# A change to a kernel

A Trainium2 kernel in raw Bass. Each change is traced through the code before it is run; then its result is given, and at the end why.

## The inputs

From the reference program:

~~~python
D_MODEL = 1024
BATCH = 1
SEQ = 512
DEPTH = 1
CONV_CH = D_MODEL
CONV_WIDTH = 31
N_HEADS = 16
HEAD_DIM = 64
ATTN_DIM = N_HEADS * HEAD_DIM
DILATION_GROUPS = ((128, 1), (512, 4), (2048, 16))
ATTN_BLOCK = 128
D_FF = 2816
FFN_CONV_WIDTH = 3
EPS = 1e-6
SPLITS = (2 * CONV_CH, 2 * CONV_CH + ATTN_DIM, 2 * CONV_CH + 2 * ATTN_DIM, 2 * CONV_CH + 3 * ATTN_DIM)
IN_COLS = 2 * CONV_CH + 3 * ATTN_DIM + 2 * D_MODEL
DEPTH_2 = 2
CHUNK = 64
Q_BLOCK = 128
N_MIXERS = 3
HEAD_DIM_2 = D_MODEL // N_HEADS
INNER = N_HEADS * HEAD_DIM_2
IDX_HEADS = 8
IDX_DIM = 64
TOPK_MAX = 256
DIFF_HEADS = N_HEADS // 2
DIFF_DIM = HEAD_DIM_2
ROPE_THETA = 10000.0
LN_EPS = 1e-5
RMS_EPS = 1e-5
ALPHA = (2.0 * DEPTH_2) ** 0.25
BETA = (8.0 * DEPTH_2) ** -0.25
A_IN = 4 * INNER + IDX_HEADS * IDX_DIM + IDX_HEADS + IDX_DIM
B_IN = 4 * INNER
C_IN = 4 * INNER
_drawn_inputs = setup_inputs
def setup_inputs(seed=0):
    out = dict(first_inputs(seed))
    for name, value in second_inputs(seed + 1).items():
        if name != "x":
            out[name + "_2"] = value
    return out
def setup_inputs(seed=0):
    import zlib
    import numpy as np
    out = dict(_drawn_inputs(seed))
    spreads = {}
    factors = {'gate_b': 8.0, 'conv_b': 3.847, 'q_norm_g': 3.914, 'k_norm_g': 3.407, 'ffn_conv_b': 3.867}
    for name, (base, spread) in spreads.items():
        noise = np.random.default_rng([zlib.crc32(name.encode()), seed]).standard_normal(out[name].shape)
        drawn = base * np.exp(spread * noise) if base else spread * noise
        out[name] = __import__('jax').numpy.asarray(drawn.astype(out[name].dtype))
    for name, factor in factors.items():
        out[name] = (out[name] * factor).astype(out[name].dtype)
    return out
~~~

## The kernel

This version passes the check below. Parts that the changes do not touch are left out, as marked.

~~~python
from contextlib import ExitStack
import concourse.bass as bass
import numpy as np
from concourse import mybir
F32 = mybir.dt.float32
F32R = mybir.dt.float32r
ALU = mybir.AluOpType
ACT = mybir.ActivationFunctionType
AX = mybir.AxisListType
P = 128
SEQ = 512
TT = SEQ // P
D = 1024
KT = D // P
HEADS = 16
HD = 64
PAIRS = HEADS // 2
CW = 31
FF = 2816
FT = FF // P
FCW = 3
IH = 8
TOPK = 128
CHUNK = 64
EPS = 1e-6
# ... lines 26 to 28 left out
SLOTS = 4
BIG = 1e30
# ... lines 31 to 46 stand in the diff
    ("up", 2 * FT), ("down", FT), ("idx", 5), ("q2", 8), ("kv2", 16), ("g2", 8), ("out_a", 8),
    ("qk_b", 2), ("v_b", 8), ("stick", 3 * PAIRS - 2), ("out_b", 8),
]
SLAB0, _n = {}, 0
for _name, _count in PHASES:
    SLAB0[_name] = _n
    _n += _count
SLABS = _n
# ... lines 55 to 61 stand in the diff
for _name, _count in TILES:
# ... lines 63 to 68 stand in the diff
for _name, _turned, _after in [("n1", 1, None), ("mix", 0, "gates"), ("n2", 1, "w_out"),
                               ("n3", 1, "up"), ("n4", 1, "g2")]:
# ... lines 71 to 75 left out
A_FILL = [[4, 2, 0, 2]] + 2 * [[2, 2, 0, 2], [2, 2, 0, 2], [1, 1, 0, 2]] + [[1, 1, 0, 2]] + [[2, 2]]
B_FILL = [[3, 1, 0, 2]] + (PAIRS - 2) * [[1, 1, 0, 2]] + [[1, 1, 0, 0]]
# ... lines 78 to 84 left out
A_QUARTERS, A_SLABS = quarters(A_FILL, 0)
B_QUARTERS, B_SLABS = quarters(B_FILL, 0)
# ... lines 87 to 95 left out
OUT_B_BANKS = (0, 1, 2, 3), (4, 5, 6, 7)
# ... lines 97 to 101 left out
CONSTS = dict(ident=P, ones=P, dist=SEQ, nlnw=SEQ, slopes=HEADS, chunk=P, nbig=2 * P,
# ... lines 103 to 111 left out
C_AT, C_W = columns(CONSTS)
S_AT, S_W = columns(SMALL)
def program(nc, x, wstream, consts, small, lnv, out):
    with ExitStack() as ctx:
        def fixed(name, shape, dt=F32):
            return ctx.enter_context(nc.sbuf_tensor(name, shape, dt))
        sems = {}
        def sem(name):
            if name not in sems:
                sems[name] = ctx.enter_context(nc.semaphore(name))
            return sems[name]
        PSUM = ctx.enter_context(nc.psum_tensor("PSUM", [P, 8, SEQ], F32))
        W_HI = fixed("W_HI", [P, SLOTS, SLAB], F32R)
        W_LO = fixed("W_LO", [P, SLOTS, SLAB], F32R)
        X_HI = fixed("X_HI", [P, KT, SEQ], F32R)
        X_LO = fixed("X_LO", [P, KT, SEQ], F32R)
        scope = ExitStack()
        def tmp(name, shape, dt=F32):
            return scope.enter_context(nc.sbuf_tensor(name, shape, dt))
        with nc.sbuf_tensor("O_HI", [P, TT, D], F32R) as O_HI:
            with nc.sbuf_tensor("O_LO", [P, TT, D], F32R) as O_LO:
                pass
        QKV = tmp("QKV", [P, 3, TT, D])
        with nc.sbuf_tensor("HEAD_BIAS", [P, 2, SEQ], F32) as HEAD_BIAS:
# ... lines 136 to 143 left out
        CONV_LO = conv.enter_context(nc.sbuf_tensor("CONV_LO", [P, KT, SEQ], F32R))
        conv.enter_context(nc.sbuf_tensor("pad", [P, KT, CW + 1], F32))
        CONV = conv.enter_context(nc.sbuf_tensor("CONV", [P, KT, SEQ], F32))
        CONV_ROOT = conv.enter_context(nc.sbuf_tensor("CONV_ROOT", [P, 2, SEQ], F32))
# ... lines 148 to 150 left out
        CONV_SQ = CONV_IN[:, :, 0:SEQ]
# ... lines 152 to 155 left out
        QK_HI = attention_buffer("QK_HI", [P, 2, 2, SEQ], F32R)
        QK_LO = attention_buffer("QK_LO", [P, 2, 2, SEQ], F32R)
# ... lines 158 to 166 left out
        GATE_TANH = attention_buffer("GATE_TANH", [P, 1, SEQ])
# ... lines 168 to 171 left out
        INDEX_Q = index_buffer("INDEX_Q", [P, TT, SEQ])
        INDEX_KW = index_buffer("INDEX_KW", [P, TT, IH + HD])
        INDEX_KW_T = index_buffer("INDEX_KW_T", [P, SEQ])
        INDEX_K = index_buffer("INDEX_K", [P, TT, P])
        INDEX_Q_T = index_buffer("INDEX_Q_T", [P, TT, SEQ])
        INDEX_K_T = index_buffer("INDEX_K_T", [P, SEQ])
# ... lines 178 to 184 left out
        def stick_buffer(name, shape, dt=F32):
            return stick.enter_context(nc.sbuf_tensor(name, shape, dt))
# ... lines 187 to 194 left out
        with nc.sbuf_tensor("NORM_GAINS", [P, 2, D], F32) as NORM_GAINS:
# ... lines 196 to 203 left out
        FFN_HI = ffn.enter_context(nc.sbuf_tensor("FFN_HI", [P, FT, SEQ], F32R))
        FFN_LO = ffn.enter_context(nc.sbuf_tensor("FFN_LO", [P, FT, SEQ], F32R))
        ffn.close()
        fixed("AREA", [P, AREA])
        GATE_A = fixed("GATE_A", [P, KT, SEQ])
        GATE_B = fixed("GATE_B", [P, KT, SEQ])
        CONST = fixed("CONST", [P, C_W])
        SMALLS = fixed("SMALLS", [P, S_W])
# ... lines 212 to 218 left out
        RESIDUAL = GATE_B[:, :, :].rearrange("p k s -> p (k s)").rearrange("p (t d) -> p t d", t=TT)
# ... lines 220 to 233 left out
        def pt_block(pt, h, qb):
            return pt[:, h, qb:4 * qb + 1:3, :]
        def pt_count(i, qb, h=1):
            return 6 * i + (1, 2, 3 + h, 5 + h)[qb]
# ... lines 238 to 243 stand in the diff
        tile_free = sem("tile_free")
        def cst(name):
            return CONST[:, C_AT[name]]
        def sml(name):
            return SMALLS[:, S_AT[name]]
        ident = cst("ident")
        st_q, st_k = qscale[:, 0:1], sml("kg")
        def need(eng, name, count):
            if not (isinstance(count, int) and count <= 0):
                eng.wait_ge(sem(name), count + CREDIT)
        def give(eng, *names):
            for name in names:
                eng.sem_inc(sem(name), CREDIT)
        def dup(ap, n):
            return ap.unsqueeze(2).to_broadcast([*ap.shape, n])
        def after(eng, name, count):
            if count > 0:
                eng.wait_ge(sem(name), count)
# ... lines 262 to 266 left out
        def _(sp):
            for t in range(TT):
                sp.dma_start(X_TOKENS[:, t, :], x[t * P:(t + 1) * P, :]).then_inc(x_in[t], 16)
# ... lines 270 to 276 stand in the diff
                    c = slice(n * D // parts, (n + 1) * D // parts)
                    sp.wait_ge(sem("normed"), TT + t + n + 1)
                    sp.dma_start(out[t * P:(t + 1) * P, c], RESIDUAL[:, t, c]).then_inc(sem("stored"), 16)
            sp.wait_ge(sem("stored"), 16 * (TT + 1))
        @block.gpsimd
        def _(pool):
            def remainder(n):
                r = n % SLOTS
                if n in ACT_NEGATED:
                    pool.wait_ge(sem("w_neg_act"), n - ACT_NEGATED.start + 1)
                else:
                    pool.wait_ge(w_hi_in[r], 16 * (n // SLOTS + 1))
                    pool.tensor_scalar(W_LO[:, r, :], W_HI[:, r, :].bitcast(F32), -1.0, 0.0, ALU.mult, ALU.add)\
                        .then_inc(w_neg, 1)
                    pool.wait_ge(w_neg, n + 1 if n < ACT_NEGATED.start else n + 1 - len(ACT_NEGATED))
# ... lines 292 to 301 stand in the diff
        def _(pe):
            def slab_ready(n):
# ... lines 304 to 315 left out
            def turn_scaled(scaled, free):
                for c in range(2):
                    if c:
                        pe.wait_ge(tile_free, free)
                    for t in range(TT):
                        if c == 0:
                            pe.wait_ge(sem("x_scaled"), scaled + t + 1)
                        for k in range(4 * c, 4 * c + 4):
                            mm = pe.transpose(PSUM[:, k, t * P:(t + 1) * P], X_TOKENS[:, t, k * P:(k + 1) * P], ident)
                            if t == TT - 1:
# ... lines 326 to 338 stand in the diff
                            pe.wait_ge(tile_free, t0 - upper if first else t0 + 4 * i + j - 3)
                        for k in range(KT):
                            w = slice(k * P, (k + 1) * P)
                            if first and j == 0:
                                ready(k)
                            mm = mm3(PSUM[:, bank, :], W_HI[:, s, w], W_LO[:, s, w], hi(k), lo(k),
                                     k == 0, k == KT - 1)
                        mm.then_inc(slab_done, 1)
                turn(0, True)
                for i in range(1, PHASE_SLABS[name] // 4):
                    turn(i, False)
            def t_half(bank, s0, kts, hi, lo, free, ready=None, tokens=None, aside=None, slabs=None):
                pe.wait_ge(tile_free, free)
                banks = bank if isinstance(bank, tuple) else range(bank, bank + TT)
                def products(n, t):
                    s = (s0 + n) % SLOTS
                    for kk in range(2):
                        k = 2 * n + kk
                        if ready and t == 0:
                            ready(k)
                        a, w = slice(t * P, (t + 1) * P), slice(kk * SEQ, (kk + 1) * SEQ)
                        lh, ll = (hi[:, t, o_part(k)], lo[:, t, o_part(k)]) if hi is O_HI else (hi[:, k, a], lo[:, k, a])
                        mm = mm3(PSUM[:, banks[t], :], lh, ll, W_HI[:, s, w], W_LO[:, s, w], k == 0, k == kts - 1)
                    return mm
                def slab(n):
                    s = (s0 + n) % SLOTS
                    slab_ready(s0 + n)
                    for kk in range(2):
                        k = 2 * n + kk
                        if ready:
                            ready(k)
                        for t in range(TT):
                            a, w = slice(t * P, (t + 1) * P), slice(kk * SEQ, (kk + 1) * SEQ)
                            lh, ll = (hi[:, t, o_part(k)], lo[:, t, o_part(k)]) if hi is O_HI else (hi[:, k, a], lo[:, k, a])
# ... lines 373 to 380 stand in the diff
                        for n in (kts // 2 - 2, kts // 2 - 1):
                            if t == 0:
                                slab_ready(s0 + n)
                            mm = products(n, t)
                            if t == TT - 1:
                                mm.then_inc(slab_done, 1)
                        if t < TT - 1:
                            mm.then_inc(sem(tokens), 1)
            def t_phase(name, ready=None, kts=KT, hi=X_HI, lo=X_LO, first_bank=0, ahead=0, tokens=None, aside=None):
# ... lines 390 to 401 stand in the diff
                    slab_ready(s0 + n)
                    pe.wait_ge(tile_free, free)
                for k in range(2 * part, 2 * part + 2):
                    w = slice(k * P, (k + 1) * P)
                    mm = mm3(PSUM[:, bank, :], W_HI[:, s, w], W_LO[:, s, w], X_HI[:, k, :], X_LO[:, k, :],
# ... lines 407 to 422 stand in the diff
                    if q == 0:
                        after(pe, f"{a}_qk_lo", 2 * i + 2)
# ... lines 425 to 432 left out
                def turn_p(i, q):
                    after(pe, f"{a}_exp", 8 * i + 2 * q + 2)
                    for h in range(2):
# ... lines 436 to 443 stand in the diff
                            after(pe, f"{a}_pt_lo", pt_count(i, 2, h))
                        at = h * (q + 1) * P if q < 2 else 0
# ... lines 446 to 448 left out
                        if q > 1 or h == 1:
                            mm.then_inc(sem(f"{a}_pturned"), 1)
# ... lines 451 to 457 stand in the diff
                    for q in range(TT):
                        mm = pe.transpose(PSUM[:, out_bank(a, i)[0], q * P:(q + 1) * P], INVERSE[:, o_part(q)], ident)
                    mm.then_inc(sem(f"{a}_iturned"), 1)
                def values(i):
# ... lines 462 to 464 left out
                    for h in range(2):
                        for kb in range(TT):
                            r = slice(4 * kb, 3 * kb + 4)
                            for part in (PT_HI, PT_LO):
                                mm = pe.matmul(PSUM[:, out_bank(a, i)[h], kb * P:], ATT_V[:, kb, h, :],
# ... lines 470 to 480 stand in the diff
                pe.wait_ge(tile_free, t0)
                for i in range(PAIRS):
# ... lines 483 to 507 left out
            def attention_out(last_scores, last_values, fill):
                s0, t0 = SLAB0["attn_out"], TILE0["attn_out"]
                def part(n, ks):
                    s = (s0 + n) % SLOTS
                    for k in ks:
                        w = slice(k * P, (k + 1) * P)
                        pe.wait_ge(sem("a_ol"), k + 1)
                        mm = mm3(PSUM[:, n, :], W_HI[:, s, w], W_LO[:, s, w], O_HI[:, :, o_part(k)], O_LO[:, :, o_part(k)],
                                 k == 0, k == KT - 1)
                    return mm
                fill(PAIRS, 0)
                last_scores()
                fill(PAIRS, 1)
                last_values()
                pe.wait_ge(sem("a_biased"), 8 * PAIRS)
                for n in range(2):
                    slab_ready(s0 + n)
                    part(n, range(KT - 1))
                for n in range(2):
                    part(n, (KT - 1,)).then_inc(slab_done, 1)
                pe.wait_ge(tile_free, t0)
                for n in range(2, KT):
                    slab_ready(s0 + n)
                    part(n, range(KT)).then_inc(slab_done, 1)
            def out_a(last_scores, last_values, fill):
                s0, t0 = SLAB0["out_a"], TILE0["out_a"]
                def ready(k):
                    pe.wait_ge(sem("b_ol"), k + 1)
                pe.wait_ge(sem("b_biased"), 8 * PAIRS)
                pe.wait_ge(sem("b_add"), 2 * PAIRS - 2)
                t_half(0, s0, KT, O_HI, O_LO, TILE0["g2"] + 1, ready, slabs=(0,))
                last_scores()
                t_half(0, s0, KT, O_HI, O_LO, TILE0["g2"] + 1, ready, slabs=(1,))
                last_values()
                t_half(0, s0, KT, O_HI, O_LO, TILE0["g2"] + 1, ready, slabs=(2, 3))
                pe.wait_ge(sem("b_add"), 2 * PAIRS)
                t_half(4, s0 + KT // 2, KT, O_HI, O_LO, t0, tokens="out_a_token")
            def stick_attention():
# ... lines 546 to 611 left out
                s0, t0 = SLAB0["out_b"], TILE0["out_b"]
                def ready(k):
# ... lines 614 to 616 left out
                free = TILE0["stick"]
# ... lines 618 to 623 left out
                pe.wait_ge(sem("c_wt_lo"), 4 * PAIRS)
                t_half(OUT_B_BANKS[1], s0 + KT // 2, KT, O_HI, O_LO, t0, tokens="out_b_token")
# ... lines 626 to 643 stand in the diff
            def turn_residual(ks, bank, ready):
                pe.wait_ge(tile_free, ready)
                for t in range(TT):
                    for k in ks:
# ... lines 648 to 658 stand in the diff
                w = slice(k * n, (k + 1) * n)
# ... lines 660 to 691 stand in the diff
                s = (SLAB0["qk_b"] + j) % SLOTS
                slab_ready(SLAB0["qk_b"] + j)
# ... lines 694 to 706 left out
        def _(act):
            def copy_x(name, scale):
                act.wait_ge(slab_done, X_FREE[name])
                for k in range(KT):
                    act.wait_ge(sem("x_turned"), X_TURNS[name] + k + 1)
                    act.activation(X_HI[:, k, :], PSUM[:, k, :], ACT.Copy,
                                   scale=scale[:, k:k + 1] if scale is not None else 1.0).then_inc(sem("x_hi"), 1)
# ... lines 714 to 723 left out
            def copy_tokens(name, j0, halves, first_bank=0):
                s0 = SLAB0[name]
                for n in halves:
                    i, c = n // 2, n % 2
                    act.wait_ge(slab_done, s0 + 4 * n + 4)
                    for t in range(TT):
                        dst = QKV[:, bass.ds(i + j0, 1), t, c * SEQ:(c + 1) * SEQ]
                        bank = (first_bank + 4 * c) % 8 + t
                        act.activation(dst, PSUM[:, bank:bank + 1, :], ACT.Copy).then_inc(tile_free, 1)
            def load_exp_table():
                act.activation(warm[:, :], zero[:, :], ACT.Exp).then_inc(sem("warmed"), 1)
            def attention(a, sq, sk, name, table, begun=None):
                s0 = SLAB0[name]
# ... lines 737 to 743 stand in the diff
                    act.activation(V_HI, QKV[:, 2, :, o_part(i)].rearrange("p t (h d) -> p t h d", d=HD), ACT.Copy)\
                        .then_inc(sem(f"{a}_v_hi"), 1)
# ... lines 746 to 756 left out
                def pt_hi(i, q, h=None):
# ... lines 758 to 760 left out
                    if h is None:
                        dst, src = pt_block(PT_HI, slice(0, 2), q), \
                            PSUM[:, TURN_BANK[q], 0:2 * n].rearrange("p (h b c) -> p h b c", h=2, c=P)
                    else:
                        dst, src = pt_block(PT_HI, h, q), PSUM[:, TURN_BANK[h], 0:n].rearrange("p (b c) -> p b c", c=P)
# ... lines 766 to 772 left out
                def inverse_t(i):
                    after(act, "a_iturned", i + 1)
                    after(act, "a_o", i)
                    act.activation(INVERSE[:, :], PSUM[:, out_bank("a", i)[0], :], ACT.Copy).then_inc(sem("a_it"), 1)
                def out_hi(i):
                    after(act, f"{a}_o", i + 1)
                    act.activation(O_HI[:, :, o_part(i)], QKV[:, 1, :, o_part(i)], ACT.Copy).then_inc(sem(f"{a}_oh"), 1)
                def gate(n):
                    act.wait_ge(slab_done, s0 + n + 1)
                    if a == "a":
                        half, tile = A_GATES[n]
                        if half:
                            act.activation(GATE_B[:, tile, :], PSUM[:, SLAB_BANK, :], ACT.Tanh, scale=0.5,
                                           bias=half_gate_b[:, KT + tile:KT + tile + 1]).then_inc(tile_free, 1)
                        else:
                            after(act, "a_gated", tile)
                            act.activation(GATE_TANH[:, 0, :], PSUM[:, SLAB_BANK, :], ACT.Tanh, scale=0.5,
# ... lines 790 to 796 stand in the diff
                qk_hi(0, 0)
                qk_hi(0, 1)
# ... lines 799 to 872 left out
            def conv_square(k):
                act.wait_ge(sem("conv_step"), 2 * CW * (k // 2 + 1))
                act.activation(CONV_SQ[:, k, :], CONV[:, k, :], ACT.Square).then_inc(sem("conv_sq"), 1)
            for n in range(5):
                s0, j, c = SLAB0["qkv"] + 4 * n, n // 2, n % 2
                for k in range(3):
# ... lines 879 to 885 stand in the diff
                    conv_square(k)
            def conv_silu():
                act.wait_ge(sem("conv_mean"), 1)
                act.activation(CONV_ROOT[:, 0, :], CONV_ROOT[:, 0, :], ACT.Sqrt).then_inc(sem("conv_root"), 1)
# ... lines 890 to 893 left out
                for k in range(KT):
                    act.wait_ge(sem("conv_silu"), k + 1)
                    act.activation(CONV_HI[:, k, :], CONV[:, k, :], ACT.Copy).then_inc(sem("conv_hi"), 1)
# ... lines 897 to 915 stand in the diff
            for k in range(KT):
                act.wait_ge(sem("mixed"), k + 1)
                act.activation(X_HI[:, k, :], GATE_A[:, k, :], ACT.Copy, scale=0.5).then_inc(sem("x_hi"), 1)
            load_root_table()
            root_mean_squares(RESIDUAL, X_TOKENS, 1, lambda t: (tile_free, TILE0["w_out"] + TT + t + 1))
# ... lines 921 to 923 left out
            for i in range(0, FT // 2):
                for m in range(2):
                    for v in range(2):
                        act.wait_ge(slab_done, s0 + 4 * i + 2 * m + v + 1)
                        need(act, "u_lo", 2 * i + m - 1)
                        act.activation(FFN_CONV[:, 2 * m + v, :], PSUM[:, 2 * m + v, :], ACT.Identity,
                                       scale=SMALLS[:, bass.ds(i * 12 + (S_AT["fw"].start + (2 * m + v) * 3 + 2), 1)],
# ... lines 931 to 940 left out
            for k in range(KT):
                act.wait_ge(sem("x_turned"), X_TURNS["n3"] + k + 1)
                act.activation(X_HI[:, k, :], PSUM[:, (k + 4) % KT, :], ACT.Copy).then_inc(sem("x_hi"), 1)
            s0 = SLAB0["idx"]
            act.wait_ge(slab_done, s0 + 4)
            for t in range(TT):
                act.activation(INDEX_Q[:, t, :], PSUM[:, 4 + t, :], ACT.Copy).then_inc(tile_free, 1)
            act.wait_ge(slab_done, s0 + 5)
            act.activation(INDEX_KW_T[0:IH + HD, :], PSUM[0:IH + HD, 0, :], ACT.Copy).then_inc(tile_free, 1)
# ... lines 950 to 960 stand in the diff
                need(act, "i_scores", u + 1)
# ... lines 962 to 967 stand in the diff
            attention("b", -(HD ** -0.5), 1.0, "g2", B_QUARTERS, lambda: copy_tokens("kv2", 1, (3,)))
            layer_root(1)
            act.wait_ge(slab_done, X_FREE["n4"])
# ... lines 971 to 1048 left out
        def _(dve):
# ... lines 1050 to 1071 left out
            def add_residual(name, c, t, first_bank=0):
                token_done(name, c, t)
                r = RESIDUAL[:, t, c * SEQ:(c + 1) * SEQ]
                bank = (first_bank + 4 * c) % 8 + t
                dve.tensor_tensor(r, PSUM[:, bank, :], r, ALU.add).then_inc(tile_free, 1)
            def attention(a, sq, sk, bias, name, table):
                t0 = TILE0[name]
                def head_bias(i):
                    after(dve, "a_biased", 8 * i)
                    for h in range(2):
                        dve.scalar_tensor_tensor(HEAD_BIAS[:, h, :], cst("dist"), cst("slopes")[:, 2 * i + h:2 * i + h + 1],
# ... lines 1083 to 1089 stand in the diff
                    after(dve, f"{a}_v_hi", i + 1)
                    dve.tensor_tensor(V_LO, QKV[:, 2, :, o_part(i)].rearrange("p t (h d) -> p t h d", d=HD),
# ... lines 1092 to 1106 left out
                def pt_lo(i, q, h=None):
# ... lines 1108 to 1110 left out
                    if h is None:
                        src = PSUM[:, TURN_BANK[q], 0:2 * n].rearrange("p (h b c) -> p h b c", h=2, c=P)
                    else:
                        src = PSUM[:, TURN_BANK[h], 0:n].rearrange("p (b c) -> p b c", c=P)
                    dve.tensor_tensor(pt_block(PT_LO, both, q), src, pt_block(PT_HI, both, q).bitcast(F32),
                                      ALU.subtract).then_inc(sem(f"{a}_pt_lo"), 1)
                def gate(n):
                    if a == "a":
# ... lines 1119 to 1121 left out
                        dve.wait_ge(tile_free, t0 + n + 1)
                        g = GATE_A[:, tile, :]
# ... lines 1124 to 1130 stand in the diff
                        dve.sem_inc(tile_free, 1)
                def gates(i, q):
# ... lines 1133 to 1213 left out
                step = sem("rope_step")
# ... lines 1215 to 1284 left out
            def head_squares(j, tiles=range(TT)):
                dve.wait_ge(tile_free, TILE0["qkv"] + 8 * j + 8)
                for t in tiles:
# ... lines 1288 to 1292 left out
                    dve.wait_ge(sem("q_sq"), n + 1)
                    dve.tensor_reduce(head_ms[:, n, :], QK_SQ[:, n % 2, :].rearrange("p (h e) -> p h e", e=HD),
# ... lines 1295 to 1301 stand in the diff
            dve.wait_ge(sem("conv_inv"), 1)
            for k in range(KT):
                dve.tensor_tensor(CONV[:, k, :], CONV[:, k, :], CONV_ROOT[:, 1, :], ALU.mult).then_inc(sem("conv_scaled"), 1)
# ... lines 1305 to 1320 left out
                    dve.tensor_tensor(v, v, dup(head_ms[:, j * TT + t, :], HD), ALU.mult).then_inc(sem("q_normal"), 1)
            dve.wait_ge(sem("q_normal"), 8)
# ... lines 1323 to 1328 left out
            for k in range(KT):
                g = GATE_A[:, k, :]
                dve.wait_ge(slab_done, s0 + k + 1)
# ... lines 1332 to 1334 left out
                dve.tensor_tensor(g, g, GATE_B[:, k, :], ALU.add).then_inc(sem("mixed"), 1)
                dve.wait_ge(sem("mixed"), k + 1)
                dve.sem_inc(tile_free, 1)
# ... lines 1338 to 1347 stand in the diff
            rms_scale(RESIDUAL, X_TOKENS, 1, TT - 1)
            lo_x("n2", sml("g2"))
# ... lines 1350 to 1373 left out
                                      ALU.subtract).then_inc(sem("u_lo"), 1)
# ... lines 1375 to 1383 left out
            dve.wait_ge(tile_free, TILE0["idx"] + 4)
            for t in range(TT):
                rope(INDEX_Q[:, t, :], IH, trig("cos", t), trig("sin", t), t).then_inc(sem("rope_step"), 1)
            dve.wait_ge(tile_free, TILE0["idx"] + 6)
            for t in range(TT):
                rope(INDEX_KW[:, t, IH:], 1, trig("cos", t), trig("sin", t), TT + t).then_inc(sem("rope_step"), 1)
            dve.wait_ge(sem("rope_step"), 4 * TT)
            dve.sem_inc(sem("i_roped"), TT)
            dve.wait_ge(sem("rope_step"), 8 * TT)
# ... lines 1393 to 1395 left out
            dve.sem_inc(sem("i_roped"), 1)
# ... lines 1397 to 1426 left out
            dve.wait_ge(tile_free, TILE0["kv2"] + 8)
# ... lines 1428 to 1430 left out
                        .then_inc(sem("rope_step"), 1)
            dve.wait_ge(sem("rope_step"), 4 * 16)
# ... lines 1433 to 1570 left out
    w_in, wa, wb, up = i["w_in"][0], i["w_in_a_2"][0], i["w_in_b_2"][0], i["w_up"][0]
# ... lines 1572 to 1575 left out
    qkv, gates = t_slabs(w_in[:, 2 * D:5 * D]), (f(w_in[:, 5 * D:6 * D]), f(w_in[:, 6 * D:7 * D]))
# ... lines 1577 to 1613 left out
    return dict(x=np.ascontiguousarray(i["x"][0]), wstream=np.ascontiguousarray(weight_stream(i)),
                consts=np.ascontiguousarray(constants()), small=np.ascontiguousarray(small_inputs(i)),
                lnv=np.ascontiguousarray(np.stack([i["ln_g_2"], i["ln_b_2"]])))
~~~

## The check

Each version is built for the chip and then run in the instruction-level simulator with its race detector on. The run must end, and the outputs must be finite and agree with the reference within bounds. A version can fail by a data race, a semaphore race, a deadlock, NaN or inf, wrong values, a read of memory that it has not written, or a refusal by the build. The simulator fills memory that was never written with NaN and refuses most reads of bytes that still belong to an earlier tile.

## Change 1, to the kernel above

~~~diff
--- before.py
+++ after.py
@@ -31,16 +31,16 @@
 MARK = -3e38
 CREDIT = 8
 SCORE_BANK, OUT_BANK, TURN_BANK, SLAB_BANK, QK_BANK = (0, 1), (2, 3), (4, 5), 6, 7
-FIRST_QK_BANK = dict(a=(QK_BANK, TURN_BANK[1]), b=SCORE_BANK)
-FIRST_SLAB_BANK = dict(a=SLAB_BANK, b=OUT_BANK[1])
+FIRST_QK_BANK, FIRST_SLAB_BANK = SCORE_BANK, OUT_BANK[1]
 LAST_OUT_BANK = dict(a=OUT_BANK, b=(SLAB_BANK, QK_BANK))
 def out_bank(a, i):
     return OUT_BANK if i < PAIRS - 1 else LAST_OUT_BANK[a]
-def qk_bank(a, i, j):
-    return QK_BANK if i else FIRST_QK_BANK[a][j]
-def slab_bank(a, n):
-    return SLAB_BANK if n else FIRST_SLAB_BANK[a]
+def qk_bank(i, j):
+    return QK_BANK if i else FIRST_QK_BANK[j]
+def slab_bank(n):
+    return SLAB_BANK if n else FIRST_SLAB_BANK
 CONV_STEPS = KT * CW
+INDEX_TURNS = ((TT, 0), (0, 1), (1, 2), (2, 3), (3, 0))
 AREA = 29984
 PHASES = [
     ("glu", 2 * KT), ("qkv", 20), ("early", 4), ("v_tail", 4), ("conv_out", 8), ("gates", 12), ("attn_out", 8), ("w_out", 8),
@@ -55,7 +55,7 @@
 SLAB_END = {name: SLAB0[name] + count for name, count in PHASES}
 TILES = [
     ("glu", 16), ("qkv", 20), ("early", 4), ("v_tail", 4), ("conv_out", 8), ("gates", 12), ("attn_out", 8), ("w_out", 8),
-    ("up", 2 * FT), ("down", 8), ("idx", 6), ("q2", 8), ("x_idx", 5), ("kv2", 16), ("g2", 8), ("out_a", 8),
+    ("up", 2 * FT), ("down", 8), ("idx", 6), ("x_idx", 5), ("q2", 8), ("kv2", 16), ("g2", 8), ("out_a", 8),
     ("qk_b", 2), ("v_b", 8), ("stick", 3 * PAIRS - 2), ("out_b", 8),
 ]
 TILE0, _n = {}, 8
@@ -63,6 +63,7 @@
     TILE0[_name] = _n
     _n += _count
 PHASE_SLABS = dict(PHASES)
+EARLY_REMAINDER = [SLAB_END[name] - 1 for name in ("w_out", "down", "out_a")]
 ACT_NEGATED = range(SLOTS, SLAB_END["early"])
 X0, X_TURNS, X_FREE = {}, {}, {}
 _hi = _turn = 0
@@ -238,6 +239,7 @@
         def o_part(k):
             return slice(k * P, (k + 1) * P)
         const_in, x_in = sem("const_in"), [sem(f"x_in{t}") for t in range(TT)]
+        res_in = [[sem(f"res_in{c}{t}") for t in range(TT)] for c in range(2)]
         w_hi_in = [sem(f"w_hi_in{r}") for r in range(SLOTS)]
         w_lo_in = [sem(f"w_lo_in{r}") for r in range(SLOTS)]
         w_neg, slab_done = sem("w_neg"), sem("slab_done")
@@ -270,7 +272,12 @@
             sp.dma_start(CONST[:, :], consts).then_inc(const_in, 16)
             sp.dma_start(SMALLS[:, :], small).then_inc(const_in, 16)
             sp.wait_ge(tile_free, TILE0["attn_out"] + 8)
-            sp.dma_start(RESIDUAL, x.rearrange("(t p) d -> p t d", p=P)).then_inc(sem("res_in"), 16)
+            for c in range(2):
+                for t in range(TT):
+                    if c or t:
+                        sp.wait_ge(slab_done, SLAB0["w_out"] + (4 + t // 2 if c else t))
+                    cols = slice(c * SEQ, (c + 1) * SEQ)
+                    sp.dma_start(RESIDUAL[:, t, cols], x[t * P:(t + 1) * P, cols]).then_inc(res_in[c][t], 16)
             for t in range(TT):
                 parts = 2 if t == TT - 1 else 1
                 for n in range(parts):
@@ -292,10 +299,12 @@
                 pool.dma_start(W_LO[:, r, :], wstream[n], accum_op=ALU.add).then_inc(w_lo_in[r], 16)
             pool.memset(zero[:, :], 0.0).then_inc(sem("filled"), 1)
             for n in range(SLABS):
+                if n - 1 in EARLY_REMAINDER:
+                    remainder(n - 1)
                 if n >= SLOTS:
                     pool.wait_ge(slab_done, n - SLOTS + 1)
                 pool.dma_start(W_HI[:, n % SLOTS, :], wstream[n]).then_inc(w_hi_in[n % SLOTS], 16)
-                if n:
+                if n and n - 1 not in EARLY_REMAINDER:
                     remainder(n - 1)
             remainder(SLABS - 1)
         @block.tensor
@@ -326,13 +335,13 @@
                                 mm.then_inc(sem("x_turned"), 1)
             def x_ready(name, least=0):
                 return lambda k: pe.wait_ge(sem("x_lo"), X0[name] + max(k, least) + 1)
-            def f_phase(name, ready, hi=lambda k: X_HI[:, k, :], lo=lambda k: X_LO[:, k, :], upper=0, wide=False):
+            def f_phase(name, ready, hi=lambda k: X_HI[:, k, :], lo=lambda k: X_LO[:, k, :], upper=0, wide=False, first_bank=0):
                 s0, t0 = SLAB0[name], TILE0[name]
                 def turn(i, first):
                     for j in range(4):
                         s = (s0 + 4 * i + j) % SLOTS
                         slab_ready(s0 + 4 * i + j)
-                        bank = j + 4 * (i % 2) * wide
+                        bank = first_bank + j + 4 * (i % 2) * wide
                         if wide:
                             pe.wait_ge(tile_free, t0 + max(0, 4 * i + j - 7))
                         else:
@@ -373,8 +382,8 @@
                             mm = mm3(PSUM[:, banks[t], :], lh, ll, W_HI[:, s, w], W_LO[:, s, w], k == 0, k == kts - 1)
                     mm.then_inc(slab_done, 1)
                 for n in slabs or range(kts // 2 - (2 if tokens else 0)):
-                    if aside and n == aside[0]:
-                        aside[1]()
+                    if aside and n in aside:
+                        aside[n]()
                     slab(n)
                 if tokens:
                     for t in range(TT):
@@ -390,12 +399,11 @@
                 s0, t0, n = SLAB0[name], TILE0[name], kts // 2
                 t_half(first_bank, s0, kts, hi, lo, t0 - ahead, ready)
                 t_half(4 - first_bank, s0 + n, kts, hi, lo, t0, tokens=tokens, aside=aside)
-            def t_loop(name, turns):
+            def t_loop(name, turns, first_bank=0):
                 s0, t0 = SLAB0[name], TILE0[name]
-                pe.wait_ge(tile_free, t0)
                 for i in range(0, turns):
                     for c in range(2):
-                        t_half(4 * c, s0 + 8 * i + 4 * c, KT, X_HI, X_LO, t0 + 8 * i + 4 * c - 4)
+                        t_half((first_bank + 4 * c) % 8, s0 + 8 * i + 4 * c, KT, X_HI, X_LO, t0 + 8 * i + 4 * c - 4)
             def slab_quarter(n, part, s0, bank, free):
                 s = (s0 + n) % SLOTS
                 if part == 0:
@@ -407,16 +415,15 @@
                              k == 0, k == KT - 1)
                 if part == 3:
                     mm.then_inc(slab_done, 1)
-            def softmax_attention(a, name, table):
+            def softmax_attention(a, name, table, ahead, qk_ready):
                 s0, t0 = SLAB0[name], TILE0[name]
                 def fill(i, q, some=slice(None)):
                     for n, part in table[i, q][some]:
-                        free = t0 + n if n > 1 else t0 + n * (a == "a") if n else t0 - (8 if a == "a" else 4)
-                        slab_quarter(n, part, s0, slab_bank(a, n), free)
+                        slab_quarter(n, part, s0, slab_bank(n), t0 + n if n > 1 else t0 if n else t0 - ahead)
                 def turn_qk(i, j):
                     after(pe, f"{a}_qk_lo", 2 * i + j if i else 0)
                     for t in range(TT):
-                        mm = pe.transpose(PSUM[:, qk_bank(a, i, j), t * P:(t + 1) * P], QKV[:, j, t, o_part(i)], ident)
+                        mm = pe.transpose(PSUM[:, qk_bank(i, j), t * P:(t + 1) * P], QKV[:, j, t, o_part(i)], ident)
                     mm.then_inc(sem(f"{a}_turned"), 1)
                 def scores(i, q):
                     par, n, c = i % 2, (q + 1) * P, slice(q * P, (q + 1) * P)
@@ -436,8 +443,6 @@
                         bank = TURN_BANK[q if q < 2 else h]
                         if q == 0 or q == 1 and h == 0:
                             after(pe, f"{a}_pt_lo", pt_count(i - 1, 3, q))
-                            if i == 0:
-                                after(pe, f"{a}_qk_lo", 2)
                         elif q == 2:
                             after(pe, f"{a}_pt_lo", pt_count(i, h))
                         elif q == 3:
@@ -451,7 +456,7 @@
                 def turn_inverse(i):
                     after(pe, f"{a}_spread", i + 1)
                     after(pe, f"{a}_add", 2 * i)
-                    if i == 0 and a == "b":
+                    if i == 0:
                         pe.wait_ge(tile_free, t0 + 1)
                     if i == PAIRS - 1 and a == "b":
                         pe.wait_ge(tile_free, t0 + PHASE_SLABS[name])
@@ -470,11 +475,8 @@
                                                part[:, h, r, :].rearrange("p b q -> p (b q)"),
                                                start=kb == 0 and part is PT_HI, stop=kb == TT - 1 and part is PT_LO)
                     mm.then_inc(sem(f"{a}_pv"), 1)
-                if a == "a":
-                    pe.wait_ge(sem("q_normal"), 8)
-                else:
-                    pe.wait_ge(tile_free, t0 - 4)
-                    pe.wait_ge(sem("rope_step"), 4 * 16)
+                pe.wait_ge(tile_free, t0 - ahead)
+                pe.wait_ge(*qk_ready)
                 turn_qk(0, 0)
                 turn_qk(0, 1)
                 fill(0, 0, slice(2))
@@ -626,18 +628,18 @@
             pe.wait_ge(const_in, 32)
             transpose_x("n1", X_SCALED, lambda t: (sem("x_scaled"), t + 1))
             f_phase("glu", x_ready("n1"))
-            t_loop("qkv", 2)
-            t_half(0, SLAB0["qkv"] + 16, KT, X_HI, X_LO, TILE0["qkv"] + 12)
+            t_loop("qkv", 2, first_bank=4)
+            t_half(4, SLAB0["qkv"] + 16, KT, X_HI, X_LO, TILE0["qkv"] + 12)
             for n in range(A_EARLY):
                 for part in range(4):
-                    slab_quarter(n, part, SLAB0["early"], 4 + n, TILE0["early"] - 4)
+                    slab_quarter(n, part, SLAB0["early"], n, TILE0["early"] - 4)
             pe.wait_ge(tile_free, TILE0["early"])
             pe.wait_ge(sem("conv_sum"), KT - 1)
-            pe.matmul(PSUM[:, 0, :], cst("ones"), CONV_SQ[:, 0, :], start=True, stop=True).then_inc(sem("conv_ms"), 1)
-            t_half(4, SLAB0["v_tail"], KT, X_HI, X_LO, TILE0["v_tail"])
+            pe.matmul(PSUM[:, 4, :], cst("ones"), CONV_SQ[:, 0, :], start=True, stop=True).then_inc(sem("conv_ms"), 1)
+            t_half(0, SLAB0["v_tail"], KT, X_HI, X_LO, TILE0["v_tail"])
             f_phase("conv_out", lambda k: pe.wait_ge(sem("conv_lo"), k + 1), lambda k: CONV_HI[:, k, :],
-                    lambda k: CONV_LO[:, k, :], upper=4)
-            attention_out(*softmax_attention("a", "gates", A_QUARTERS))
+                    lambda k: CONV_LO[:, k, :], upper=4, first_bank=4)
+            attention_out(*softmax_attention("a", "gates", A_QUARTERS, 8, (sem("q_normal"), 8)))
             t_phase("w_out", x_ready("mix"), ahead=4, tokens="w_out_token")
             turn_scaled(TT, TILE0["up"])
             f_phase("up", x_ready("n2"))
@@ -648,11 +650,11 @@
                         mm = pe.transpose(PSUM[:, bank + k - ks[0], t * P:(t + 1) * P], RESIDUAL[:, t, k * P:(k + 1) * P], ident)
                         if t == TT - 1:
                             mm.then_inc(sem("x_turned"), 1)
-            t_phase("down", lambda k: pe.wait_ge(sem("u_lo"), k + 1 + CREDIT), FT, FFN_HI, FFN_LO, first_bank=4,
-                    tokens="down_token", aside=(4, lambda: turn_residual(range(0, 4), 4, TILE0["down"] + 4)))
+            t_phase("down", lambda k: pe.wait_ge(sem("u_lo"), k + 1 + CREDIT), FT, FFN_HI, FFN_LO, first_bank=4, ahead=4,
+                    tokens="down_token", aside={4: lambda: turn_residual(range(0, 4), 4, TILE0["down"] + 4)})
             s0, t0 = SLAB0["idx"], TILE0["idx"]
             t_half(4, s0, KT, X_HI, X_LO, t0 - 4, x_ready("n3", 3),
-                   aside=(1, lambda: turn_residual(range(4, 8), 0, TILE0["down"] + 8)))
+                   aside={1: lambda: turn_residual(range(4, 8), 0, TILE0["down"] + 8)})
             s, n = (s0 + 4) % SLOTS, IH + HD
             slab_ready(s0 + 4)
             for k in range(KT):
@@ -660,32 +662,41 @@
                 mm = mm3(PSUM[0:n, 0, :], W_HI[:, s, w], W_LO[:, s, w], X_HI[:, k, :], X_LO[:, k, :],
                          k == 0, k == KT - 1)
             mm.then_inc(slab_done, 1)
-            s0, t0, i0 = SLAB0["q2"], TILE0["q2"], TILE0["idx"]
-            t_half(4, s0, KT, X_HI, X_LO, i0 + 4)
-            pe.wait_ge(tile_free, i0 + 5)
-            for t in range(TT):
-                mm = pe.transpose(PSUM[:, 1, t * n:(t + 1) * n], INDEX_KW_T[0:n, t * P:(t + 1) * P],
-                                  CONST[0:n, C_AT["ident"].start:C_AT["ident"].start + n])
-            mm.then_inc(sem("i_kw"), 1)
-            t_half(0, s0 + 4, KT, X_HI, X_LO, t0)
-            pe.wait_ge(tile_free, TILE0["x_idx"])
-            pe.wait_ge(sem("i_roped"), TT + 1)
-            for k in range(TT + 1):
+            s0, t0, i0, turned0 = SLAB0["q2"], TILE0["q2"], TILE0["idx"], TILE0["x_idx"]
+            def turn_weights():
+                pe.wait_ge(tile_free, i0 + 5)
                 for t in range(TT):
-                    src = INDEX_Q[:, t, k * P:(k + 1) * P] if k < TT else INDEX_K[:, t, :]
-                    mm = pe.transpose(PSUM[:, k, t * P:(t + 1) * P], src, ident)
-                mm.then_inc(sem("i_turned"), 1)
-            give(pe, "i_scores")
-            pe.wait_ge(tile_free, TILE0["x_idx"] + 5)
-            for u in range(3 * IH):
-                qb, h = u // IH + 1, u % IH
-                r = slice(h % 2 * HD, h % 2 * HD + HD)
-                need(pe, "i_relu", u - 3)
-                pe.matmul(PSUM[:, u % 4, 0:(qb + 1) * P], INDEX_Q_T[r, h // 2, qb * P:(qb + 1) * P],
-                          INDEX_K_T[r, 0:(qb + 1) * P], start=True, stop=True).then_inc(sem("i_scores"), 1)
+                    mm = pe.transpose(PSUM[:, 1, t * n:(t + 1) * n], INDEX_KW_T[0:n, t * P:(t + 1) * P],
+                                      CONST[0:n, C_AT["ident"].start:C_AT["ident"].start + n])
+                mm.then_inc(sem("i_kw"), 1)
+            def turn_index(some):
+                pe.wait_ge(sem("i_roped"), TT + 1)
+                for k, bank in some:
+                    pe.wait_ge(tile_free, turned0 + (k == TT - 1))
+                    for t in range(TT):
+                        src = INDEX_Q[:, t, k * P:(k + 1) * P] if k < TT else INDEX_K[:, t, :]
+                        mm = pe.transpose(PSUM[:, bank, t * P:(t + 1) * P], src, ident)
+                    mm.then_inc(sem("i_turned"), 1)
+            def index_scores(step):
+                if step == 0:
+                    give(pe, "i_scores")
+                    pe.wait_ge(tile_free, turned0 + 5)
+                for u in range(4 * step, 4 * step + 4):
+                    qb, h = u // IH + 1, u % IH
+                    r = slice(h % 2 * HD, h % 2 * HD + HD)
+                    need(pe, "i_relu", u - 3)
+                    pe.matmul(PSUM[:, u % 4, 0:(qb + 1) * P], INDEX_Q_T[r, h // 2, qb * P:(qb + 1) * P],
+                              INDEX_K_T[r, 0:(qb + 1) * P], start=True, stop=True).then_inc(sem("i_scores"), 1)
+            def scores_beside(k):
+                if 0 < k < 3 * IH // 4:
+                    index_scores(k)
+            t_half(4, s0, KT, X_HI, X_LO, i0 + 4,
+                   aside={1: turn_weights, 2: lambda: turn_index(INDEX_TURNS[:4]), 3: lambda: turn_index(INDEX_TURNS[4:])})
+            index_scores(0)
+            t_half(4, s0 + 4, KT, X_HI, X_LO, t0 + 4, scores_beside)
             need(pe, "i_relu", 3 * IH)
             t_loop("kv2", 2)
-            out_a(*softmax_attention("b", "g2", B_QUARTERS))
+            out_a(*softmax_attention("b", "g2", B_QUARTERS, 4, (sem("rope_step"), 4 * 16)))
             turn_scaled(2 * TT, TILE0["qk_b"])
             ready = x_ready("n4", 1)
             for j in range(2):
@@ -737,7 +748,7 @@
                 def qk_hi(i, j):
                     after(act, f"{a}_turned", 2 * i + j + 1)
                     after(act, f"{a}_scores", 4 * i - 4)
-                    act.activation(QK_HI[:, i % 2, j, :], PSUM[:, qk_bank(a, i, j), :], ACT.Copy, scale=(sq, sk)[j])\
+                    act.activation(QK_HI[:, i % 2, j, :], PSUM[:, qk_bank(i, j), :], ACT.Copy, scale=(sq, sk)[j])\
                         .then_inc(sem(f"{a}_qk_hi"), 1)
                 def v_hi(i):
                     after(act, f"{a}_pv", i)
@@ -790,7 +801,7 @@
                                            bias=half_gate_b[:, tile:tile + 1]).then_inc(tile_free, 1)
                     else:
                         after(act, "b_gated", n)
-                        act.activation(GATE_TANH[:, 0, :], PSUM[:, slab_bank(a, n), :], ACT.Tanh, scale=0.5).then_inc(sem("b_gate"), 1)
+                        act.activation(GATE_TANH[:, 0, :], PSUM[:, slab_bank(n), :], ACT.Tanh, scale=0.5).then_inc(sem("b_gate"), 1)
                 def gates(i, q):
                     for n in slabs_done(table, i, q):
                         gate(n)
@@ -879,7 +890,7 @@
                     negate(s0 + SLOTS + k)
                 act.wait_ge(slab_done, s0 + 4)
                 for t in range(TT):
-                    act.activation(QKV[:, j, t, c * SEQ:(c + 1) * SEQ], PSUM[:, 4 * c + t, :], ACT.Copy)\
+                    act.activation(QKV[:, j, t, c * SEQ:(c + 1) * SEQ], PSUM[:, 4 - 4 * c + t, :], ACT.Copy)\
                         .then_inc(tile_free, 1)
                 negate(s0 + SLOTS + 3)
                 for k in ((0, 1), (2, 3), (), (4, 5), (6, 7))[n]:
@@ -897,19 +908,19 @@
             act.wait_ge(sem("half_bias"), 1)
             for n in range(A_EARLY):
                 act.wait_ge(slab_done, SLAB0["early"] + n + 1)
-                act.activation(GATE_B[:, n, :], PSUM[:, 4 + n, :], ACT.Tanh, scale=0.5,
+                act.activation(GATE_B[:, n, :], PSUM[:, n, :], ACT.Tanh, scale=0.5,
                                bias=half_gate_b[:, KT + n:KT + n + 1]).then_inc(tile_free, 1)
             conv_silu()
             act.wait_ge(slab_done, SLAB0["v_tail"] + 4)
             for t in range(TT):
-                act.activation(QKV[:, 2, t, SEQ:], PSUM[:, 4 + t, :], ACT.Copy).then_inc(tile_free, 1)
+                act.activation(QKV[:, 2, t, SEQ:], PSUM[:, t, :], ACT.Copy).then_inc(tile_free, 1)
             act.wait_ge(sem("q_ms"), 1)
             act.activation(head_ms[:, :, :], head_ms[:, :, :], ACT.Sqrt).then_inc(sem("q_root"), 1)
             load_exp_table()
             for i in range(0, 2):
                 for j in range(4):
                     act.wait_ge(slab_done, SLAB0["conv_out"] + 4 * i + j + 1)
-                    act.activation(GATE_A[:, bass.ds(4 * i + j, 1), :], PSUM[:, j:j + 1, :], ACT.Copy)\
+                    act.activation(GATE_A[:, bass.ds(4 * i + j, 1), :], PSUM[:, 4 + j:5 + j, :], ACT.Copy)\
                         .then_inc(tile_free, 1)
             attention("a", st_q, st_k, "gates", A_QUARTERS)
             act.wait_ge(slab_done, X_FREE["mix"])
@@ -950,11 +961,15 @@
             act.wait_ge(sem("i_kw"), 1)
             act.activation(INDEX_KW[:, :, :], PSUM[:, 1, 0:TT * (IH + HD)].rearrange("p (t n) -> p t n", t=TT),
                            ACT.Copy).then_inc(tile_free, 1)
-            copy_tokens("q2", 0, range(2), first_bank=4)
-            for k in range(TT + 1):
-                act.wait_ge(sem("i_turned"), k + 1)
+            for n, (k, bank) in enumerate(INDEX_TURNS):
+                act.wait_ge(sem("i_turned"), n + 1)
                 dst = INDEX_Q_T[:, k, :] if k < TT else INDEX_K_T[:, :]
-                act.activation(dst, PSUM[:, k, :], ACT.Copy).then_inc(tile_free, 1)
+                act.activation(dst, PSUM[:, bank, :], ACT.Copy).then_inc(tile_free, 1)
+            def second_queries(c):
+                act.wait_ge(slab_done, SLAB0["q2"] + 4 * c + 4)
+                for t in range(TT):
+                    act.activation(QKV[:, 0, t, c * SEQ:(c + 1) * SEQ], PSUM[:, 4 + t, :], ACT.Copy).then_inc(tile_free, 1)
+            second_queries(0)
             give(act, "i_relu")
             for u in range(3 * IH):
                 n = (u // IH + 2) * P
@@ -962,6 +977,7 @@
                 need(act, "i_acc", u - 3)
                 act.activation(INDEX_RELU[:, u % 4, 0:n], PSUM[:, u % 4, 0:n], ACT.Relu, scale=HD ** -0.5)\
                     .then_inc(sem("i_relu"), 1)
+            second_queries(1)
             load_exp_table()
             copy_tokens("kv2", 1, range(3))
             act.wait_ge(sem("i_acc"), CREDIT + 3 * IH)
@@ -1083,7 +1099,7 @@
                                                  cst("nlnw"), ALU.mult, ALU.add).then_inc(sem("a_hb"), 1)
                 def qk_lo(i, j):
                     after(dve, f"{a}_qk_hi", 2 * i + j + 1)
-                    dve.scalar_tensor_tensor(QK_LO[:, i % 2, j, :], PSUM[:, qk_bank(a, i, j), :], (sq, sk)[j],
+                    dve.scalar_tensor_tensor(QK_LO[:, i % 2, j, :], PSUM[:, qk_bank(i, j), :], (sq, sk)[j],
                                              QK_HI[:, i % 2, j, :].bitcast(F32),
                                              ALU.mult, ALU.subtract).then_inc(sem(f"{a}_qk_lo"), 1)
                 def v_lo(i):
@@ -1124,7 +1140,7 @@
                         dve.scalar_tensor_tensor(g, GATE_TANH[:, 0, :], 1.0, g, ALU.add, ALU.mult).then_inc(sem("a_gated"), 1)
                     else:
                         after(dve, "b_gate", n + 1)
-                        dve.scalar_tensor_tensor(GATE_A[:, n, :], GATE_TANH[:, 0, :], 1.0, PSUM[:, slab_bank(a, n), :],
+                        dve.scalar_tensor_tensor(GATE_A[:, n, :], GATE_TANH[:, 0, :], 1.0, PSUM[:, slab_bank(n), :],
                                                  ALU.add, ALU.mult)\
                             .then_inc(sem("b_gated"), 1)
                         after(dve, "b_gated", n + 1)
@@ -1295,7 +1311,7 @@
                                       AX.X, ALU.add).then_inc(sem("q_ss"), 1)
             head_squares(0, [0, 1])
             dve.wait_ge(sem("conv_ms"), 1)
-            dve.tensor_scalar(CONV_ROOT[:, 0, :], PSUM[:, 0, :], 1.0 / D, EPS, ALU.mult, ALU.add)\
+            dve.tensor_scalar(CONV_ROOT[:, 0, :], PSUM[:, 4, :], 1.0 / D, EPS, ALU.mult, ALU.add)\
                 .then_inc(sem("conv_mean"), 1)
             dve.wait_ge(sem("conv_root"), 1)
             dve.reciprocal(CONV_ROOT[:, 1, :], CONV_ROOT[:, 0, :]).then_inc(sem("conv_inv"), 1)
@@ -1338,10 +1354,11 @@
                 if k:
                     mix_lo(k - 1)
             mix_lo(KT - 1)
-            dve.wait_ge(sem("res_in"), 16)
             for t in range(TT):
+                dve.wait_ge(res_in[0][t], 16)
                 add_residual("w_out", 0, t)
             for t in range(TT):
+                dve.wait_ge(res_in[1][t], 16)
                 add_residual("w_out", 1, t)
                 if t:
                     rms_scale(RESIDUAL, X_TOKENS, 1, t - 1)
~~~

### Trace

1. Hunks in order.
- Bank names: phase a now starts queries/keys in banks 0 and 1 and slab 0 in bank 3, like b. `INDEX_TURNS` is added.
- TILES: `x_idx` moves before `q2`.
- `EARLY_REMAINDER` is added; the Pool loop uses it.
- `res_in` becomes eight semaphores, with eight residual DMAs.
- `f_phase` gains `first_bank`; `aside` becomes a dict; `t_loop` loses its opening wait and gains `first_bank`.
- `softmax_attention`: new `free` value for slabs, new opening waits, `qk_lo` wait dropped, `turn_inverse` wait for both phases.
- PE main: qkv, early, conv_ms, v_tail, conv_out change banks; `down` gets `ahead=4`; the index work moves into q2.
- ACT and DVE: matching bank changes, q2 copies, residual waits.

2. Tile counts. With a start of 8: glu 8, qkv 24, early 44, v_tail 48, conv_out 52, gates 60, attn_out 72, w_out 80, up 88, down 132, idx 140, x_idx 146, q2 151, kv2 159, g2 175.

3. qkv banks. glu uses banks 0-3. The first half goes to bank 4 with free 20; banks 4-7 held the n1 turns, which glu's `x_lo` waits have already covered. The second goes to bank 0 with free 24, when all glu tiles are out. The third (bank 4) has free 28, after the first four copies; the fourth (bank 0) has free 32; the tail (bank 4) has free 36. ACT reads `4 - 4 * c + t`: bank 4 for c=0, bank 0 for c=1. These agree, so the removed opening wait was not needed.

4. early, conv_ms, v_tail, conv_out. Early goes to banks 0-3 with free 40, so the fourth qkv group is copied; ACT reads bank n. conv_ms goes to bank 4 after 44, when the tail is copied; DVE reads bank 4. v_tail goes to banks 0-3 with free 48, after the early tanhs. conv_out goes to banks 4-7 from 48. Could its first product overwrite bank 4 before DVE reads the mean square? It first waits `conv_lo`, which follows `conv_scaled`, `conv_inv` and `conv_mean`. The second turn waits 53+j, one copy per bank, and ACT reads `4 + j`. Closed.

5. Phase a opening. PE waits `tile_free` at 60 - 8 = 52, so v_tail is out of banks 0-3. Turns go to banks 0 and 1, read through `qk_bank(i, j)` on ACT and DVE. Scores then overwrite those banks after `a_qk_lo` reaches 2. Turns of P in banks 4 and 5 hold conv_out copies earlier; slab 1 waits 60, but does a turn need that? `turn_p` waits `a_exp`. The visible ACT order puts `attention("a", ...)` after the conv_out copies, so every exp follows them on a queue that the Trainium skill's PSUM page gives as strict FIFO. Closed.

6. Slab 0 of phase a. PE writes it by `slab_quarter(n, part, s0, slab_bank(n), ...)`; `slab_bank(0)` is `OUT_BANK[1]`, bank 3. Which bank does ACT read? In `gate`, branch `a == "a"`, both forms read `PSUM[:, SLAB_BANK, :]`:
 `act.activation(GATE_B[:, tile, :], PSUM[:, SLAB_BANK, :], ACT.Tanh, ...)` and
 `act.activation(GATE_TANH[:, 0, :], PSUM[:, SLAB_BANK, :], ACT.Tanh, ...)`.
 The hunk at 790 changes only the b branch. So for n=0 ACT reads bank 6, whatever `A_GATES[0]` holds. Before the change `FIRST_SLAB_BANK["a"]` was 6 and this was right.

7. What bank 6 holds then. Its last finished content is conv_out with i=1, j=2, that is output tile 6. A tanh of it is finite and is not gate slab 0. No line uses bank 3's slab 0 before `turn_inverse` or values overwrite it. The gate for one tile is wrong on every schedule, unless a race is reported earlier.

8. Ordering of that read against PE. Slab 1 goes to bank 6 with `free` = t0 = 60. The old expression gave `t0 + n * (a == "a")` = 61 for a, exactly the wait for gate 0's release. Now 60 is met by the eight conv_out copies alone. `A_FILL` starts `[4, 2, 0, 2]`: slab 0 ends in fill (0,0), giving the `slab_done` that gate 0 waits on, and slab 1's first quarter comes in fill (0,1). ACT waits `slab_done` at s0+1 and reads bank 6; PE meanwhile may write bank 6 for slab 1. Neither `slab_quarter` wait (slab ready, tile_free 60) orders it after the read.

9. Could another wait order them? It would have to be an ACT signal issued after gate 0 and waited on by PE before fill (0,1), such as a later `a_exp` in `turn_p`. The interleaving of fills with turns is left out (483-507), so this cannot be proved absent. `turn_p(0, 0)` needs only exp 2, for the first query block. The PSUM page also warns that PE writing and ACT reading one bank × quadrant together is a collision error.

10. Output bank. `turn_inverse` at i=0 waits `t0 + 1`, now in both phases, which protects bank 3 if gate 0 had read it. It arrives too late to protect bank 6. The later a slabs wait t0+n and are read from bank 6, consistent.

11. Residual. The first DMA waits 80, when every mix is done and GATE_B is free. The others wait `slab_done` of w_out at offsets 1, 2, 3, 4, 4, 5, 5; none of those slabs waits for the residual, so no cycle. DVE waits each `res_in[c][t]` for 16, one semaphore per DMA, before adding. Closed.

12. Pool. For n-1 in the early list the remainder runs before slab n's `slab_done` wait. It needs `w_hi_in` of n-1, already issued, and slot release was waited on one trip before. `w_neg` order is unchanged.

13. down: banks 4-7 with free 128; up uses banks 0-3, and the n2 turns in 4-7 were finished by `x_lo`. The second half waits 132.

14. q2 and index. First half in banks 4-7 with free 144. The weight turn goes to bank 1 after 145. Turns use banks 0, 1, 2, 3 after 146, and k=3 reuses bank 0 after 147, its ACT copy. ACT copies in the same order. Scores wait 151. The second half waits 155, after `second_queries(0)`. `scores_beside` runs steps 1 to 5, plus step 0: 24 scores, as ACT expects. ACT's relus precede `second_queries(1)`, so no cycle. kv2 starts in bank 0 at 155 after all relus, then bank 4 at 159. Closed.

15. Weighing. The mismatch in gate 0 of phase a is certain: PE writes bank 3, ACT reads bank 6. Its value would be wrong in any case. The same read is also unordered with slab 1's write to bank 6, since the wait fell from 61 to 60, and the race detector would meet that before outputs are compared. The forecast is a data race on bank 6, with wrong values as the alternative if an unprinted wait orders the pair.

Verdict before the run: it fails with a data race (chance of passing: 3 in 100).

### Result

The version failed with a data race.

~~~text
PsumBankConflict: PSUM bank conflict (core 0): Activation READ(PSUM) and the earlier PE WRITE(PSUM) both use PSUM bank 6, partitions 0-31, and nothing orders them: the earlier instruction is PE instruction #1338 and engine Activation is only synchronized with PE instructions through #1319.
Prior Instruction I-2856 :  PE Matmult out=[dt.float32@PSUM_set+3072:[[4096, 128], [1, 512]]] in=[dt.float32r@X_HI_set+1024:[[4096, 128], [1, 512]], dt.float32r@W_LO_set+1280:[[4096, 128], [1, 128]]] start_tensor_calc=False stop_tensor_calc=False tile_size=(128, 128) tile_position=(0, 0) 
Current Instruction I-10220 : ACT Activation wait:S[slab_done]>=53 out=[dt.float32@GATE_TANH_set:[[512, 128], [1, 512]]] in=[dt.float32@PSUM_set+3072:[[4096, 128], [1, 512]], dt.float32@half_gate_b_set:[[16, 128], [1, 1]], 0.5, 0] func=ActivationFunctionType.Tanh  update:S[tile_free]++1
~~~

## Trying a fix

Steps 6 and 8 found it. `slab_done>=53` is gate 0 of phase a; PSUM offset 3072 is bank 6. PE #1338, with `W_LO` offset 1280, is slab 53 at k = 2. Both `SLAB_BANK` reads must become `slab_bank(n)`; no other printed read disagrees.

~~~diff
--- before.py
+++ after.py
@@ -794,9 +794,9 @@
                         half, tile = A_GATES[n]
                         if half:
-                            act.activation(GATE_B[:, tile, :], PSUM[:, SLAB_BANK, :], ACT.Tanh, scale=0.5,
+                            act.activation(GATE_B[:, tile, :], PSUM[:, slab_bank(n), :], ACT.Tanh, scale=0.5,
                                            bias=half_gate_b[:, KT + tile:KT + tile + 1]).then_inc(tile_free, 1)
                         else:
                             after(act, "a_gated", tile)
-                            act.activation(GATE_TANH[:, 0, :], PSUM[:, SLAB_BANK, :], ACT.Tanh, scale=0.5,
+                            act.activation(GATE_TANH[:, 0, :], PSUM[:, slab_bank(n), :], ACT.Tanh, scale=0.5,
                                            bias=half_gate_b[:, tile:tile + 1]).then_inc(tile_free, 1)
                     else:
~~~

Gate 0 now reads bank 3, which slab 0 wrote, so slab 1 may fill bank 6 at 60, after all conv_out copies. Bank 3 is guarded by the wait for 61 in `turn_inverse`, and the gate's own increment supplies it. Later gates still read bank 6. No count or space changes. The remaining risk is a fault that this stop hid, in the left-out order of attention or the moved index work; a pass is likely. Chance of passing: 88 in 100.

The patched version passed the check.

The pass bears out the cause: gate 0 now reads the bank that PE wrote. No chip ran the patched version. It cures the fault, adds no wait and gives up no overlap or part of the change. The forecast's guard on bank 3 rests on the order of `turn_inverse` and `values` in left-out lines 483-507. The try says that both reads must change, which is too strong for the `GATE_B` line: the message shows gate 0 in the `GATE_TANH` branch, and for n above 0 `slab_bank(n)` is `SLAB_BANK`, so that edit changes no read here.

## Why change 1 failed

The rule is the PSUM page's in the Trainium skill: two engines on one bank and quadrant need an order, whatever the addresses. Before the change, PE wrote slab 0 into the bank that ACT read, and `t0 + n * (a == "a")` held slab 1 until gate 0 had released it. A chip is harmed too: gate 0 takes the wrong bank on every schedule, and an overlap with PE raises a collision.

The trace in hindsight. The forecast was right, by the true cause. Steps 6 and 8 decided it and hold: the read left in bank 6, and the wait lowered from 61 to 60. Step 7 names `turn_inverse` among the writers of bank 3, but at i=0 it writes `out_bank(a, i)[0]`, bank 2; `values` writes both. Step 9 rested on left-out lines and kept open whether a later signal orders the pair; the message settles that none does. Step 9 is also too narrow in asking for an ACT signal: DVE waits `tile_free` at `t0 + n + 1` in its own `gate`, so a later DVE signal that PE waits on could have carried the order too. Its write to `GATE_TANH` also shows that `A_GATES[0]` takes the second branch, which step 6 left open. The wrong value of step 7 goes with the same repair, though no run shows it by itself. The pass of the patched version supports the closures of steps 3 to 5 and 11 to 14 in the simulator only.

To carry over. When a change moves a PSUM product to another bank, check that every reader, on each engine and in each branch, moves with it. When it relaxes a wait that guarded a bank, check that no access left on that bank still needs the wait for its order.
